# A change to a kernel

A Trainium2 kernel in Tile for eight cores. Each change is traced through the code before it is run; then its result is given, and at the end why.

## The inputs

From the reference program:

~~~python
D_MODEL = 1024
BATCH = 1
SEQ = 1024
DEPTH = 1
CONV_CH = D_MODEL // 2
CONV_K = 3
N_HEADS = 8
HEAD_DIM = (D_MODEL // 2) // N_HEADS
N_KV_HEADS = 2
GQA = N_HEADS // N_KV_HEADS
N_BRANCH = 3
CMP_BLOCK = 32
CMP_STRIDE = 16
CMP_HIDDEN = 256
SEL_BLOCK = 64
SEL_TOP = 16
WINDOW = 512
Q_BLOCK = 128
D_FF = ((8 * D_MODEL // 3 + 255) // 256) * 256
NORM_EPS = 1e-6
kernel_name = "hymba_conv_nsa_alibi_block"
_drawn_inputs = setup_float32
def setup_float32(seed: int = 0) -> dict:
    key = jax.random.key(0)
    ks = jax.random.split(key, 20)
    nrm = jax.random.normal
    d_in = sum(_proj_sizes())
    f = jnp.float32
    return {
        "x": nrm(ks[0], (BATCH, SEQ, D_MODEL), f),
        "norm1_g": 1.0 + 0.1 * nrm(ks[1], (DEPTH, D_MODEL), f),
        "w_in": nrm(ks[2], (DEPTH, D_MODEL, d_in), f) * D_MODEL ** -0.5,
        "conv_w": nrm(ks[3], (DEPTH, CONV_K, CONV_CH), f) * CONV_K ** -0.5,
        "k_cmp_pos": 0.1 * nrm(ks[4], (DEPTH, CMP_BLOCK, HEAD_DIM), f),
        "k_cmp_w1": nrm(ks[5], (DEPTH, CMP_BLOCK * HEAD_DIM, CMP_HIDDEN), f) * (CMP_BLOCK * HEAD_DIM) ** -0.5,
        "k_cmp_w2": nrm(ks[6], (DEPTH, CMP_HIDDEN, HEAD_DIM), f) * CMP_HIDDEN ** -0.5,
        "v_cmp_pos": 0.1 * nrm(ks[7], (DEPTH, CMP_BLOCK, HEAD_DIM), f),
        "v_cmp_w1": nrm(ks[8], (DEPTH, CMP_BLOCK * HEAD_DIM, CMP_HIDDEN), f) * (CMP_BLOCK * HEAD_DIM) ** -0.5,
        "v_cmp_w2": nrm(ks[9], (DEPTH, CMP_HIDDEN, HEAD_DIM), f) * CMP_HIDDEN ** -0.5,
        "gn_conv_g": 1.0 + 0.1 * nrm(ks[10], (DEPTH, CONV_CH), f),
        "gn_nsa_g": 1.0 + 0.1 * nrm(ks[11], (DEPTH, N_HEADS * HEAD_DIM), f),
        "w_out": nrm(ks[12], (DEPTH, CONV_CH + N_HEADS * HEAD_DIM, D_MODEL), f) * (CONV_CH + N_HEADS * HEAD_DIM) ** -0.5,
        "norm2_g": 1.0 + 0.1 * nrm(ks[13], (DEPTH, D_MODEL), f),
        "w_gate": nrm(ks[14], (DEPTH, D_MODEL, D_FF), f) * D_MODEL ** -0.5,
        "w_up": nrm(ks[15], (DEPTH, D_MODEL, D_FF), f) * D_MODEL ** -0.5,
        "w_down": nrm(ks[16], (DEPTH, D_FF, D_MODEL), f) * D_FF ** -0.5,
        "norm_f_g": 1.0 + 0.1 * nrm(ks[17], (D_MODEL,), f),
    }
def setup_float32(seed=0):
    import zlib
    import numpy as np
    out = dict(_drawn_inputs(seed))
    spreads = {}
    factors = {'k_cmp_pos': 8.0}
    for name, (base, spread) in spreads.items():
        noise = np.random.default_rng([zlib.crc32(name.encode()), seed]).standard_normal(out[name].shape)
        drawn = base * np.exp(spread * noise) if base else spread * noise
        out[name] = __import__('jax').numpy.asarray(drawn.astype(out[name].dtype))
    for name, factor in factors.items():
        out[name] = (out[name] * factor).astype(out[name].dtype)
    return out
def setup_inputs():
    return {k: jnp.asarray(v).astype(jnp.bfloat16) for k, v in setup_float32(0).items()}
~~~

## The kernel

This version passes the check below. Parts that the changes do not touch are left out, as marked.

~~~python
import numpy as np
import ml_dtypes
import concourse.bass as bass
from concourse import mybir
from concourse.libnrt import PhysicalAddress
from concourse.masks import make_identity
from concourse.replica_groups import get_dma_mask_from_physical, logical_to_physical_core_id
AF = mybir.ActivationFunctionType
ALU = mybir.AluOpType
AX = mybir.AxisListType
BF = mybir.dt.bfloat16
F32 = mybir.dt.float32
GROUPS = [list(range(8))]
# ... lines 14 to 31 left out
    to = logical_to_physical_core_id(base + arm.logical % 8, arm.node_id_4)
    return sum(bin(get_dma_mask_from_physical(logical_to_physical_core_id(base + r, arm.node_id_4), to)).count("1")
               for r in senders)
def _tables():
# ... lines 36 to 38 left out
    for h in range(8):
        s = 2.0 ** -(h + 1)
        qc[h] = np.stack([np.full(1024, s), np.full(1024, s), -s * 32.0 * (j // 32), -s * (j % 32)])
    ce = 16 * np.arange(63) + 31
    kcc = np.stack([np.ones(63), 32.0 * (ce // 32), ce % 32, np.ones(63), np.ones(63)])
    a = np.arange(128)
    mu = np.where(a[None, :] > a[:, None], NEG, 0.0)
    mw = np.where(a[None, :] <= a[:, None], NEG, 0.0)
    t = np.arange(1024)
    mc = np.where(ce[None, :] > t[:, None], NEG, 0.0)
    mcq = mc.reshape(8, 128, 63).transpose(1, 0, 2).reshape(128, 504)
    masks = np.concatenate([mu, mu.T, mw, mw.T, mcq], axis=1)
    hm = np.ones((8, 2))
    hm[0] = 0.0
    c = lambda v: np.ascontiguousarray(v).astype(ml_dtypes.bfloat16)
    return c(kc), c(qc), c(kcc), c(masks), c(mc.T), np.ascontiguousarray(hm).astype(np.float32)
def kernel(tc, ins, outs):
    nc = tc.nc
    out = outs[0]
    kc_np, qc_np, kcc_np, masks_np, mct_np, hm_np = _tables()
    t_kc = nc.inline_tensor(kc_np, name="t_kc")
    t_qc = nc.inline_tensor(qc_np, name="t_qc")
    t_kcc = nc.inline_tensor(kcc_np, name="t_kcc")
# ... lines 62 to 67 stand in the diff
    w_up = ins["w_up"][0].rearrange("(k p) c -> p k c", p=128)
    w_down = ins["w_down"][0].rearrange("(k p) c -> p k c", p=128)
    with tc.sbuf_pool(name="sb", bufs=1) as sb, tc.sbuf_pool(name="wk", bufs=2) as wk, \
            tc.psum_pool(name="pp", bufs=2) as pp:
        def ps_a(name, dt=F32, shape=None):
            return pp.tile(shape or [128, 512], dt, name=name, tag="pa", bufs=3)
        def ps_b(name, dt=F32, shape=None):
            return pp.tile(shape or [128, 512], dt, name=name, tag="pb", bufs=2)
        def ps_o(name, dt=F32, shape=None):
            return pp.tile(shape or [128, 512], dt, name=name, tag="po", bufs=1)
        def sml(name, dt=F32, shape=None):
            return pp.tile(shape or [128, 512], dt, name=name, tag="sml", bufs=1)
        def mid(name, dt=F32, shape=None):
            return pp.tile(shape or [128, 512], dt, name=name, tag="mid", bufs=1)
# ... lines 82 to 85 left out
        def hold(ins_, on, cls=DC.Sync):
            tc.add_manual_dep(ins_.ins, on.ins.name, mybir.DependencyInfo(cls, DR.DATA), reason="load order")
        def ld(dst, src, on=None):
            d = nc.sync.dma_start(out=dst, in_=src)
            if on is not None:
                hold(d, on)
            return d
# ... lines 93 to 95 left out
        warm = sb.tile([128, 512], BF, name="warm")
        nc.vector.memset(warm[:], 0.0)
# ... lines 98 to 100 left out
        nc.vector.memset(ones[:], 1.0)
        x_sb = sb.tile([128, 1024], BF, name="x_sb", tag="t8")
        ld(x_sb[:], ins["x"][0, bass.ds(pid * 128, 128), :])
        wkv = sb.tile([128, 8, 792], BF, name="wkv", tag="B")
        wq = wslot("wq", "A")
        for half in range(2):
            ld(wkv[:, half * 4:half * 4 + 4], w_in[:, half * 4:half * 4 + 4, 2048:2840])
        vec2 = sb.tile([44, 128], BF, name="vec2")
        ld(vec2[0:12, :], ins["conv_w"].rearrange("o k (r f) -> (o k r) f", f=128))
# ... lines 110 to 117 stand in the diff
        kas = {b: sb.tile([128, 1024], BF, name="ka" + b) for b in "sw"}
        kac = sb.tile([128, 63], BF, name="kac")
        for one in (*kas.values(), *qas.values(), kac):
            nc.vector.memset(one[64:128, :], 0.0)
        for b in "swc":
            ld(qas[b][65:69, :], t_qc[bass.ds(pid, 1)].rearrange("o r t -> (o r) t"))
        for b in "sw":
            ld(kas[b][64:69, :], t_kc[:, :])
        ld(kac[64:69, :], t_kcc[:, :])
        xh = sb.tile([2, 1024], BF, name="xh", tag="t2")
        hoff = nc.sync.snap((pid * 128 + 1022) % 1024)
        ld(xh[:], ins["x"][0, bass.ds(hoff, 2), :])
        hm = sb.tile([2, 1], F32, name="hm")
        ld(hm[:], t_hm[bass.ds(pid, 1), :].rearrange("o t -> t o"))
        vecs = sb.tile([24, 128], BF, name="vecs")
        nc.scalar.dma_start(out=vecs[0:8, :], in_=ins["norm1_g"].rearrange("o (r f) -> (o r) f", f=128))
        nc.scalar.dma_start(out=vecs[8:16, :], in_=ins["norm2_g"].rearrange("o (r f) -> (o r) f", f=128))
        nc.scalar.dma_start(out=vecs[16:20, :], in_=ins["gn_conv_g"].rearrange("o (r f) -> (o r) f", f=128))
        nc.scalar.dma_start(out=vecs[20:24, :], in_=ins["gn_nsa_g"].rearrange("o (r f) -> (o r) f", f=128))
        wact = sb.tile([128, 1], F32, name="wact")
        nc.scalar.activation(wact[:], warm[:, 0:1], AF.Exp)
        idt = sb.tile([128, 128], BF, name="idt")
        make_identity(nc, idt[:])
# ... lines 141 to 143 left out
        nc.gpsimd.memset(vac[:, 64:65], 1.0)
        w2 = {kind: sb.tile([32, 8, 64], BF, name="w2" + kind) for kind in ("k", "v")}
        masks = sb.tile([128, 1016], BF, name="masks")
        mU, mUT, mW, mWT = (masks[:, i * 128:(i + 1) * 128] for i in range(4))
        mC = masks[:, 512:1016]
        mCT = sb.tile([63, 1024], BF, name="mCT")
        def rstd(ss, n, width, name):
            ms = sb.tile([n, 1], F32, name=name + "_ms")
            nc.gpsimd.tensor_scalar(ms[:], ss, 1.0 / width, EPS, op0=ALU.mult, op1=ALU.add)
# ... lines 153 to 161 stand in the diff
        r1 = rstd(ss1[:], 128, 1024, "n1")
        u = sb.tile([128, 1024], BF, name="u", tag="t3")
        nc.vector.tensor_scalar(u[:], x_sb[:], r1[:], None, op0=ALU.mult)
        pv = sml("pv", BF, [128, 24])
        nc.tensor.transpose(pv[:], vecs[:], idt[0:24, 0:24])
        vT = sb.tile([128, 24], F32, name="vT")
        nc.vector.tensor_copy(vT[:], pv[:])
        g1T, g2T, gcT, gnT = vT[:, 0:8], vT[:, 8:16], vT[:, 16:20], vT[:, 20:24]
        uT = sb.tile([128, 8, 130], BF, name="uT")
        ptrs = [ps_a("ptr", BF, [128, 4, 128]) for _ in range(2)]
        for k in range(8):
            nc.tensor.transpose(ptrs[k // 4][:, k % 4], u[:, k * 128:(k + 1) * 128], idt[:])
        nc.vector.tensor_tensor(uT[:, 0:4, 2:130], ptrs[0][:], g1T[:, 0:4].unsqueeze(2).to_broadcast([128, 4, 128]), op=ALU.mult)
        for k in range(4, 8):
            nc.scalar.activation(uT[:, k, 2:130], ptrs[1][:, k - 4], AF.Copy, scale=g1T[:, k:k + 1])
# ... lines 177 to 181 left out
        for a in (2, 3, 0, 1):
            pk = ps_a("pk", F32, [128, 128])
# ... lines 184 to 197 left out
        with tc.collective(replica_groups=GROUPS, shared_outs=[ckr[:]], sems=1, stream="c") as cc:
            (s0,) = cc.sems
            cc.remote_dma_broadcast_einops(ckr[:], cx[:].rearrange("p a t -> p (a t)"), remote_sem=s0, repeat="R p f -> S p R f")
            cc.wait_inc(s0, 16, acquire=[ckr[:]])
# ... lines 202 to 219 left out
        for e in range(2):
            qxe = nc.scalar.activation(qx[:, 4 + e:8:2], pqs[1][e * 64:e * 64 + 64], AF.Copy, scale=0.125)
        vr = sb.tile([128, 8, 134], BF, name="vr")
        rt = lambda ap: ap.rearrange("p (r t) -> p r t", t=128)
        with tc.collective(replica_groups=GROUPS, shared_outs=[vr[:], qas["w"][:], kas["s"][:], kas["w"][:]], sems=4, stream="a") as cc:
            s0, s1, s2, s3 = cc.sems
            P2P = "R p S f -> S p R f"
            cc.remote_dma_broadcast_einops(rt(kas["s"][0:64, :]), kx[:, :, 0], remote_sem=s0, rearrange=P2P)
            cc.remote_dma_broadcast_einops(rt(kas["w"][0:64, :]), kx[:, :, 1], remote_sem=s1, rearrange=P2P)
            cc.remote_dma_broadcast_einops(vr[:], vx[:], remote_sem=s2, rearrange=P2P)
            cc.remote_dma_broadcast_einops(rt(qas["w"][0:64, :]), qx[:], remote_sem=s3, rearrange=P2P)
            cc.wait_inc(s0, 16, acquire=[kas["s"][:]])
            cc.wait_inc(s1, 16, acquire=[kas["w"][:]])
            cc.wait_inc(s2, 16, acquire=[vr[:]])
            xw = cc.wait_inc(s3, 16, acquire=[qas["w"][:]])
        pv2 = sml("pv2", BF, [128, 44])
        nc.tensor.transpose(pv2[:], vec2[:], idt[0:44, 0:44])
        cwT = sb.tile([128, 12], F32, name="cwT")
        nc.vector.tensor_copy(cwT[:], pv2[:, 0:12])
        posT = sb.tile([128, 32], BF, name="posT")
        nc.vector.tensor_copy(posT[:], pv2[:, 12:44])
# ... lines 241 to 262 stand in the diff
        def gelu():
            nc.vector.tensor_tensor(h2[:], hv[:], hv[:], op=ALU.mult)
            nc.vector.tensor_scalar(h3[:], h2[:], 0.044715, 1.0, op0=ALU.mult, op1=ALU.add)
            nc.vector.tensor_tensor(h2[:], h3[:], hv[:], op=ALU.mult)
            nc.scalar.activation(h3[:], h2[:], AF.Tanh, scale=GC)
# ... lines 268 to 278 stand in the diff
            rh = rstd(ssh[:], 2, 1024, "nh")
            rhm = sb.tile([2, 1], F32, name="rhm")
            nc.vector.tensor_tensor(rhm[:], rh[:], hm[:], op=ALU.mult)
            uh = sb.tile([2, 1024], BF, name="uh", tag="t1")
            nc.vector.tensor_scalar(uh[:], xh[:], rhm[:], None, op0=ALU.mult)
            return uh
        def halo2(uh):
            pth = sml("pth", BF, [128, 8, 2])
            for k in range(8):
                nc.tensor.transpose(pth[:, k], uh[:, k * 128:(k + 1) * 128], idt[0:2, 0:2])
            nc.vector.tensor_tensor(uT[:, :, 0:2], pth[:], g1T.unsqueeze(2).to_broadcast([128, 8, 2]), op=ALU.mult)
        def cmp_kv():
            pkc = sml("pkc", F32, [64, 63])
            for r in range(8):
                nc.tensor.matmul(pkc[:], w2["k"][:, r], hr[:, r, 0:63], start=r == 0, stop=r == 7)
            last = nc.vector.tensor_scalar(kac[0:64, :], pkc[:], 0.5, None, op0=ALU.mult)
            pvc = sml("pvc", F32, [63, 64])
            for r in range(8):
                nc.tensor.matmul(pvc[:], hr[:, r, 63:126], w2["v"][:, r], start=r == 0, stop=r == 7)
            nc.vector.tensor_scalar(vac[:, 0:64], pvc[:], 0.5, None, op0=ALU.mult)
            return last
        o_x = sb.tile([128, 2, 8, 64], BF, name="o_x", tag="t6")
        o_acc = sb.tile([128, 8, 64], F32, name="o_acc", tag="t2")
        gcol = {"s": 131, "w": 132, "c": 130}
        vcol = {"s": 0, "w": 65}
        def add_group(i0, b, po, mode):
            isl = slice(i0, i0 + 4)
            pos = wk.tile([128, 4, 65], F32, name="pos", bufs=2)
            nc.scalar.copy(pos[:], po[:])
            rec = wk.tile([128, 4], F32, name="rec", bufs=4)
            if b == "c":
                nc.vector.tensor_scalar(rec[:], pos[:, :, 64], 1e-30, None, op0=ALU.max)
                nc.vector.reciprocal(rec[:], rec[:])
            else:
                nc.vector.reciprocal(rec[:], pos[:, :, 64])
            cf = wk.tile([128, 4], F32, name="cf", bufs=4)
            nc.vector.tensor_tensor(cf[:], rec[:], vr[:, isl, gcol[b]], op=ALU.mult)
            cfb = cf[:].unsqueeze(2).to_broadcast([128, 4, 64])
            if mode == "first":
                nc.gpsimd.tensor_tensor(o_acc[:, isl], pos[:, :, 0:64], cfb, op=ALU.mult)
            elif mode == "mid":
                tmp = wk.tile([128, 4, 64], F32, name="tmp", bufs=2)
                nc.gpsimd.tensor_tensor(tmp[:], pos[:, :, 0:64], cfb, op=ALU.mult)
                nc.gpsimd.tensor_tensor(o_acc[:, isl], tmp[:], o_acc[:, isl], op=ALU.add)
            else:
                tmp = wk.tile([128, 4, 64], F32, name="tmp", bufs=2)
# ... lines 325 to 335 stand in the diff
            js = keys(b, i)
            n = len(js) * 128
            nch = (n + 511) // 512
            nm = wk.tile([128, 1], BF, name="nm", bufs=6)
            part = wk.tile([128, 2], F32, name="part", bufs=4) if nch > 1 else None
            for c in range(nch):
                c0, cw = c * 512, min(512, n - c * 512)
                k0 = js[0] * 128 + c0
                ps = ps_a("ps")
                extra = []
                if c == nch - 1:
                    extra.append((cw - 128, mU))
                if c == 0 and b == "w" and i >= 4:
                    extra.append((0, mW))
                for ei, (eo, em) in enumerate(extra):
# ... lines 351 to 362 stand in the diff
            nc.scalar.copy(qas[b][64:65, i * 128:(i + 1) * 128], pr[64:65, :])
        def stage_b(b, i):
            qt = qas[b][:, i * 128:(i + 1) * 128]
            js = keys(b, i)
            pe = wk.tile([128, 1024], BF, name="pe", tag="b2", bufs=6)
            probs[b, i] = pe
            for c in range(0, len(js), 4):
                jc = js[c:c + 4]
                pt = ps_b("pt")
                for jj, j in enumerate(jc):
                    em = mUT if j == i else (mWT if (b == "w" and j == i - 4) else None)
                    dst = pt[:, jj * 128:(jj + 1) * 128]
                    nc.tensor.matmul(dst, kas[b][:, j * 128:(j + 1) * 128], qt, start=True, stop=em is None)
                    if em is not None:
                        nc.tensor.matmul(dst, idt[:], em, start=False, stop=True)
                nc.scalar.activation(pe[:, c * 128:(c + len(jc)) * 128], pt[:, 0:len(jc) * 128], AF.Exp)
        def stage_c(b, i, po):
            js = keys(b, i)
            pe = probs[b, i]
            for jj, j in enumerate(js):
# ... lines 383 to 397 stand in the diff
        def conv_mm(c, bi):
            if bi == 0:
                conv_ps[c] = mid("pc", F32, [128, 390])
            nm_ = ("cc", "ch", "cb")[bi]
            for k in range(8):
                nc.tensor.matmul(conv_ps[c][:, bi * 130:bi * 130 + 130], wc[nm_][:, k, c * 128:(c + 1) * 128], uT[:, k, :], start=k == 0, stop=k == 7)
        def conv_ew(c):
            pc = conv_ps[c]
            ccs = wk.tile([128, 390], F32, name="ccs", tag="b2", bufs=6)
            nc.scalar.copy(ccs[:], pc[:])
            nc.vector.tensor_tensor(ccs[:, 130:260], ccs[:, 0:130], ccs[:, 130:260], op=ALU.mult)
            uu = ccs[:, 130:260]
            t0 = wk.tile([128, 3, 128], F32, name="t0", tag="b2", bufs=6)
            nc.vector.tensor_scalar(t0[:, 0], uu[:, 0:128], cwT[:, c:c + 1], None, op0=ALU.mult)
            for q in (1, 2):
                nc.vector.scalar_tensor_tensor(t0[:, q], uu[:, q:q + 128], cwT[:, 4 * q + c:4 * q + c + 1], t0[:, q - 1], op0=ALU.mult, op1=ALU.add)
            y = ccs[:, 0:128]
            nc.vector.tensor_tensor(y, t0[:, 2], ccs[:, 262:390], op=ALU.mult)
            nc.gpsimd.tensor_tensor(ysq[:, c], y, y, op=ALU.mult)
            nc.gpsimd.tensor_scalar(yg[:, c], y, gcT[:, c:c + 1], None, op0=ALU.mult)
        co = sb.tile([128, 1024], BF, name="co", tag="t1")
        rcs = []
        def conv_stat():
            pss = sml("pss", F32, [128, 1])
            for c in range(4):
                nc.tensor.matmul(pss[:], ysq[:, c], ones[:], start=c == 0, stop=c == 3)
            ssc = sb.tile([128, 1], F32, name="ssc")
            nc.vector.tensor_copy(ssc[:], pss[:])
            rcs.append(rstd(ssc[:], 128, 512, "nc"))
        def conv_out(d):
            pco = mid("pco")
            for c in range(4):
                nc.tensor.matmul(pco[:], yg[:, c], woc[:, c, d * 512:(d + 1) * 512], start=c == 0, stop=c == 3)
            nc.scalar.activation(co[:, d * 512:(d + 1) * 512], pco[:], AF.Copy, scale=rcs[0][:])
# ... lines 432 to 441 left out
        def cmp_max(hf):
            pr = sml("prc", F32, [65, 512])
            for i in range(4):
                nc.tensor.matmul(pr[64:65, i * 128:(i + 1) * 128], nmc[:, hf * 4 + i:hf * 4 + i + 1], idt[:], start=True, stop=True)
            nc.scalar.copy(qas["c"][64:65, hf * 512:hf * 512 + 512], pr[64:65, :])
        def cmp_b(hf):
            sl = slice(hf * 512, hf * 512 + 512)
            ptc = ps_b("ptc", F32, [63, 512])
            nc.tensor.matmul(ptc[:], kac[:], qas["c"][:, sl], start=True, stop=False, skip_group_check=True)
            nc.tensor.matmul(ptc[:], idt[0:63, 0:63], mCT[:, sl], start=False, stop=True, skip_group_check=True)
            nc.scalar.activation(pec[:, sl], ptc[:], AF.Exp)
        def cmp_c(hf, mode):
            po = ps_o("poc", F32, [128, 4, 65])
            for i in range(4):
                nc.tensor.matmul(po[:, i], pec[:, (hf * 4 + i) * 128:(hf * 4 + i + 1) * 128], vac[:], start=True, stop=True)
            add_group(hf * 4, "c", po, mode)
        units = [("w", i) for i in (7, 6, 5, 4)] + [("s", i) for i in (3, 2, 1, 0)] + \
                [("w", i) for i in (3, 2, 1, 0)] + [("s", i) for i in (4, 5, 6, 7)]
        pos_ = {}
        def do_c(n):
            b, i = units[n]
            if n % 4 == 0:
# ... lines 464 to 477 stand in the diff
            if n + 1 < 16:
                put_max(*units[n + 1])
            if n == 14:
# ... lines 481 to 490 stand in the diff
                ld(x2[:], ins["x"][0, bass.ds((pid // 2) * 256, 256), :].rearrange("(s p) d -> p s d", p=128))
                wgt = sb.tile([128, 8, 1408], BF, name="wgt")
                wut = sb.tile([128, 8, 1408], BF, name="wut")
                wds = [sb.tile([128, 4, 1024], BF, name="wd0", tag="A"), sb.tile([128, 4, 1024], BF, name="wd1", tag="B")]
                gf = sb.tile([128, 1024], BF, name="gf", tag="t3")
                for wt, wsrc in ((wgt, w_gate), (wut, w_up)):
                    ld(wt[:, :, 0:512], wsrc[:, :, 0:512])
            if n == 9:
# ... lines 499 to 512 stand in the diff
            if n == 13:
# ... lines 514 to 537 stand in the diff
        ov = o_r[:].rearrange("p s r f -> p s (r f)")
# ... lines 539 to 568 stand in the diff
                pu2 = ps_a("pu2", BF, [128, 4, 128])
                for k in range(4):
                    nc.tensor.transpose(pu2[:, k], u2[:, (hf * 4 + k) * 128:(hf * 4 + k + 1) * 128], idt[:])
                ks = slice(hf * 4, hf * 4 + 4)
                if hf:
                    nc.vector.tensor_tensor(u2T[:, ks, t * 128:(t + 1) * 128], pu2[:], g2T[:, ks].unsqueeze(2).to_broadcast([128, 4, 128]), op=ALU.mult)
                else:
                    for k in range(4):
                        nc.scalar.activation(u2T[:, k, t * 128:(t + 1) * 128], pu2[:, k], AF.Copy, scale=g2T[:, k:k + 1])
        act = sb.tile([128, 11, 256], BF, name="act")
        CH = ((0, 4), (4, 4), (8, 3))
        def gate_up(t, q):
            f0, nf = CH[q]
            tk = slice(t * 128, t * 128 + 128)
            cw = nf * 128
            pg = ps_a("pg")
            pu = ps_b("pu")
            for dst, wt in ((pg, wgt), (pu, wut)):
                for f in range(nf):
                    for k in range(8):
                        nc.tensor.matmul(dst[:, f * 128:(f + 1) * 128], wt[:, k, (f0 + f) * 128:(f0 + f + 1) * 128], u2T[:, k, tk], start=k == 0, stop=k == 7)
            th = wk.tile([128, 512], F32, name="th", tag="b2", bufs=6)
            nc.scalar.activation(th[:, 0:cw], pg[:, 0:cw], AF.Tanh, scale=0.5)
            sl_ = wk.tile([128, 512], F32, name="sl_", tag="b2", bufs=6)
            nc.vector.scalar_tensor_tensor(sl_[:, 0:cw], th[:, 0:cw], 1.0, pg[:, 0:cw], op0=ALU.add, op1=ALU.mult)
# ... lines 594 to 629 stand in the diff
                for arm in tc.SwitchCoreId([E.Pool], n=256):
                    r = arm.logical % 8
                    if r % 2 == t:
                        cc.remote_dma(allo[:, r // 2], fin[:], remote_sem=s0, **_to(arm, 0))
                    else:
                        cc.wait_entry_barrier(synchronizes=[allo[:]])
# ... lines 636 to 656 stand in the diff
        gate_up(1, 1)
        finish(0, mg)
        gate_up(1, 2)
        mg = down(1)
        finish(1, mg)
        order.__exit__(None, None, None)
~~~

## The check

Each version is built for the chip and then run in the instruction-level simulator with its race detector on. The run must end, and the outputs must be finite and agree with the reference within bounds. A version can fail by a data race, a semaphore race, a deadlock, NaN or inf, wrong values, a read of memory that it has not written, or a refusal by the build. The simulator fills memory that was never written with NaN and refuses most reads of bytes that still belong to an earlier tile. Tile gives a tile its slot at its first write; tiles of one tag take their slots in the order in which the code first writes them, while other ready work may be reordered; a deadlock over slots is found when the kernel is built.

## Change 1, to the kernel above

~~~diff
--- before.py
+++ after.py
@@ -62,6 +62,7 @@
     t_masks = nc.inline_tensor(masks_np, name="t_masks")
     t_mct = nc.inline_tensor(mct_np, name="t_mct")
     t_hm = nc.inline_tensor(hm_np, name="t_hm")
+    t_zero = nc.inline_tensor(np.zeros((1, 4096), ml_dtypes.bfloat16), name="t_zero")
     w_in = ins["w_in"][0].rearrange("(k p) c -> p k c", p=128)
     w_out = ins["w_out"][0].rearrange("(k p) c -> p k c", p=128)
     w_gate = ins["w_gate"][0].rearrange("(k p) c -> p k c", p=128)
@@ -110,8 +111,6 @@
         ld(vec2[12:28, :], ins["k_cmp_pos"].rearrange("o (r a) d -> (o r) (a d)", a=2))
         ld(vec2[28:44, :], ins["v_cmp_pos"].rearrange("o (r a) d -> (o r) (a d)", a=2))
         w1 = {kind: sb.tile([128, 16, 32], BF, name="w1" + kind) for kind in ("k", "v")}
-        for kind in ("k", "v"):
-            ld(w1[kind][:], ins[kind + "_cmp_w1"][0].rearrange("(j p) c -> p j c", p=128))
         for half in range(2):
             ld(wq[:, half * 4:half * 4 + 4], w_in[:, half * 4:half * 4 + 4, 1536:2048])
         qas = {b: sb.tile([128, 1024], BF, name="qa" + b) for b in "swc"}
@@ -153,9 +152,11 @@
             r = sb.tile([n, 1], F32, name=name + "_r")
             nc.gpsimd.tensor_tensor(r[:], ms[:], half_c[0:n], op=ALU.pow)
             return r
-        wps = mid("wps")
-        for _ in range(30):
-            nc.tensor.matmul(wps[:, 0:256], warm[:, 0:128], warm[:, 0:256], start=True, stop=True)
+        def keep_warm(n, w=256):
+            wps = mid("wps")
+            for _ in range(n):
+                nc.tensor.matmul(wps[:, 0:w], warm[:, 0:128], warm[:, 0:w], start=True, stop=True)
+        keep_warm(30)
         junk = sb.tile([128, 1024], BF, name="junk")
         ss1 = sb.tile([128, 1], F32, name="ss1")
         nc.scalar.activation(junk[:], x_sb[:], AF.Square, accum_out=ss1[:])
@@ -241,22 +242,24 @@
         for a in range(4):
             nc.vector.tensor_copy(ck[:, a], ckr[:, :, a * 64:a * 64 + 64])
         ckf = ck[:].rearrange("p a r t -> p a (r t)")
+        nc.gpsimd.tensor_copy(qas["s"][0:64, :], qas["w"][0:64, :])
+        nc.gpsimd.tensor_copy(qas["c"][0:64, :], qas["w"][0:64, :])
         cb = sb.tile([32, 2], F32, name="cb")
-        pb = ps_a("pb", F32, [32, 2])
-        for ki, kind in enumerate(("k", "v")):
-            for j in range(16):
-                nc.tensor.matmul(pb[:, ki:ki + 1], w1[kind][:, j], posT[:, ki * 16 + j:ki * 16 + j + 1], start=j == 0, stop=j == 15)
-        nc.vector.tensor_copy(cb[:], pb[:])
-        ph = ps_a("ph", F32, [32, 4, 63])
-        for ki, kind in enumerate(("k", "v")):
-            for j in range(16):
-                nc.tensor.matmul(ph[:, ki * 2:ki * 2 + 2], w1[kind][:, j], ckf[:, ki * 2:ki * 2 + 2, j:j + 497:8], start=j == 0, stop=j == 15)
         gt = [sb.tile([32, 4, 63], F32, name=f"gt{q}") for q in range(3)]
         hv, h2, h3 = gt
-        for ki in range(2):
-            nc.scalar.activation(hv[:, ki * 2:ki * 2 + 2], ph[:, ki * 2:ki * 2 + 2], AF.Identity, bias=cb[:, ki:ki + 1])
-        nc.gpsimd.tensor_copy(qas["s"][0:64, :], qas["w"][0:64, :])
-        nc.gpsimd.tensor_copy(qas["c"][0:64, :], qas["w"][0:64, :])
+        def bias_mm():
+            pb = sml("pb", F32, [32, 2])
+            for ki, kind in enumerate(("k", "v")):
+                for j in range(16):
+                    nc.tensor.matmul(pb[:, ki:ki + 1], w1[kind][:, j], posT[:, ki * 16 + j:ki * 16 + j + 1], start=j == 0, stop=j == 15)
+            nc.vector.tensor_copy(cb[:], pb[:])
+        def hidden_mm():
+            ph = mid("ph", F32, [32, 4, 63])
+            for ki, kind in enumerate(("k", "v")):
+                for j in range(16):
+                    nc.tensor.matmul(ph[:, ki * 2:ki * 2 + 2], w1[kind][:, j], ckf[:, ki * 2:ki * 2 + 2, j:j + 497:8], start=j == 0, stop=j == 15)
+            for ki in range(2):
+                nc.scalar.activation(hv[:, ki * 2:ki * 2 + 2], ph[:, ki * 2:ki * 2 + 2], AF.Identity, bias=cb[:, ki:ki + 1])
         hsb = sb.tile([32, 2, 2, 63], BF, name="hsb")
         hx = sb.tile([32, 8, 2, 63], BF, name="hx")
         hr = sb.tile([32, 8, 126], BF, name="hr")
@@ -268,11 +271,12 @@
         def gelu2():
             nc.vector.scalar_tensor_tensor(hsb[:].rearrange("p k h n -> p (k h) n"), h3[:], 1.0, hv[:], op0=ALU.add, op1=ALU.mult)
             for h in range(2):
-                nc.vector.tensor_copy(hx[:, 4 * h:4 * h + 4], hsb[:, :, h].unsqueeze(1).to_broadcast([32, 4, 2, 63]))
+                hxe = nc.vector.tensor_copy(hx[:, 4 * h:4 * h + 4], hsb[:, :, h].unsqueeze(1).to_broadcast([32, 4, 2, 63]))
             with tc.collective(replica_groups=GROUPS, shared_outs=[hr[:]], sems=1, stream="c") as cc:
                 (s0,) = cc.sems
                 cc.remote_dma_broadcast_einops(hr[:], hx[:].rearrange("p s k n -> p s (k n)"), remote_sem=s0, rearrange="R p S f -> S p R f")
                 cc.wait_inc(s0, 16, acquire=[hr[:]])
+            return hxe
         def halo():
             ssh = sb.tile([2, 1], F32, name="ssh")
             nc.scalar.activation(junk[0:2], xh[:], AF.Square, accum_out=ssh[:])
@@ -325,11 +329,13 @@
                 nc.vector.tensor_tensor(tmp[:], pos[:, :, 0:64], cfb, op=ALU.mult)
                 for t in range(2):
                     two = lambda ap: ap.unsqueeze(2).to_broadcast([128, 2, 2, 64])
-                    nc.vector.tensor_tensor(o_x[:, t, i0:i0 + 4].rearrange("p (a e) f -> p a e f", e=2),
-                                            two(tmp[:, t::2]), two(o_acc[:, i0 + t:i0 + 4:2]), op=ALU.add)
+                    done = nc.vector.tensor_tensor(o_x[:, t, i0:i0 + 4].rearrange("p (a e) f -> p a e f", e=2),
+                                                   two(tmp[:, t::2]), two(o_acc[:, i0 + t:i0 + 4:2]), op=ALU.add)
+                return done
         def keys(b, i):
             return list(range(0 if b == "s" else max(0, i - 4), i + 1))
         maxes = {}
+        amax = {}
         probs = {}
         def stage_a(b, i):
             qt = qas[b][:, i * 128:(i + 1) * 128]
@@ -351,12 +357,13 @@
                     nc.tensor.matmul(ps[:, eo:eo + 128], idt[:], em, start=ei == 0, stop=False, skip_group_check=True)
                 nc.tensor.matmul(ps[:, 0:cw], qt, kas[b][:, k0:k0 + cw], start=not extra, stop=True, skip_group_check=True)
                 if nch == 1:
-                    nc.vector.tensor_reduce(nm[:], ps[:, 0:cw], axis=AX.X, op=ALU.max, negate=True)
+                    last = nc.vector.tensor_reduce(nm[:], ps[:, 0:cw], axis=AX.X, op=ALU.max, negate=True)
                 else:
                     nc.vector.tensor_reduce(part[:, c:c + 1], ps[:, 0:cw], axis=AX.X, op=ALU.max, negate=True)
             if nch > 1:
-                nc.vector.tensor_tensor(nm[:], part[:, 0:1], part[:, 1:2], op=ALU.min)
+                last = nc.vector.tensor_tensor(nm[:], part[:, 0:1], part[:, 1:2], op=ALU.min)
             maxes[b, i] = nm
+            amax[b, i] = last
         def put_max(b, i):
             pr = sml("pr", F32, [65, 128])
             nc.tensor.matmul(pr[64:65, :], maxes[b, i][:], idt[:], start=True, stop=True)
@@ -383,15 +390,15 @@
                 nc.tensor.matmul(po[:, i % 4], pe[:, jj * 128:(jj + 1) * 128], vr[:, j, vcol[b]:vcol[b] + 65],
                                  start=jj == 0, stop=jj == len(js) - 1)
         wc = {}
-        ld(masks[:, 512:1016], t_masks[:, 512:1016], on=xw)
-        ld(mCT[:], t_mct[:, :])
         for kind in ("k", "v"):
-            ld(w2[kind][:], ins[kind + "_cmp_w2"][0].rearrange("(r p) c -> p r c", p=32))
-        for ci, nm_ in enumerate(("cc", "ch", "cb")):
+            ld(w1[kind][:], ins[kind + "_cmp_w1"][0].rearrange("(j p) c -> p j c", p=128), on=qxe)
+        CONV = (("cc", 512), ("ch", 1024), ("cb", 0))
+        for ci, (nm_, c0) in enumerate(CONV):
             wc[nm_] = wslot("w" + nm_, "CDE"[ci])
-            c0 = {"cb": 0, "cc": 512, "ch": 1024}[nm_]
-            for hf in range(2):
-                ld(wc[nm_][:, hf * 4:hf * 4 + 4], w_in[:, hf * 4:hf * 4 + 4, c0:c0 + 512])
+        def conv_loads(hf, on):
+            for nm_, c0 in CONV:
+                ld(wc[nm_][:, :, hf * 256:hf * 256 + 256], w_in[:, :, c0 + hf * 256:c0 + hf * 256 + 256], on=on)
+        conv_loads(0, None)
         yg = sb.tile([128, 4, 128], BF, name="yg")
         ysq = sb.tile([128, 4, 128], BF, name="ysq")
         conv_ps = {}
@@ -464,14 +471,14 @@
                 pos_[n // 4] = ps_o("po", F32, [128, 4, 65])
             stage_c(b, i, pos_[n // 4])
             if n % 4 == 3:
-                add_group(i // 4 * 4, b, pos_[n // 4], ("first", "first", "mid", "last")[n // 4])
+                return add_group(i // 4 * 4, b, pos_[n // 4], ("first", "first", "mid", "last")[n // 4])
         LA = 3
         stage_a(*units[0])
-        gelu()
+        keep_warm(4)
         stage_a(*units[1])
-        gelu2()
         put_max(*units[0])
         stage_a(*units[2])
+        bias_mm()
         for n in range(16):
             if n + LA < 16:
                 stage_a(*units[n + LA])
@@ -481,10 +488,22 @@
                 cmp_c(1, "mid")
             elif n >= 2:
                 do_c(n - 2)
+            if n == 0:
+                hidden_mm()
+            if n == 1:
+                gelu()
+            if n == 2:
+                hxe = gelu2()
+                ld(masks[:, 512:1016], t_masks[:, 512:1016], on=hxe)
+                ld(mCT[:], t_mct[:, :])
+                for kind in ("k", "v"):
+                    ld(w2[kind][:], ins[kind + "_cmp_w2"][0].rearrange("(r p) c -> p r c", p=32))
+                conv_loads(1, None)
+            if n == 7:
+                ldev = cmp_kv()
             if n == 4:
-                ldev = cmp_kv()
                 woc = wslot("woc", "F", [128, 4, 1024])
-                ld(woc[:], w_out[:, 0:4], on=ldev)
+                ld(woc[:], w_out[:, 0:4], on=amax[units[5]])
                 won = wslot("won", "G", [128, 4, 1024])
                 ld(won[:], w_out[:, 4:8])
                 x2 = sb.tile([128, 2, 1024], BF, name="x2")
@@ -499,14 +518,18 @@
                 cmp_a()
             if n in (11, 12):
                 cmp_max(n - 11)
+            if n == 0:
+                uh = halo()
             if n == 1:
-                uh = halo()
-            if n == 2:
                 halo2(uh)
-            if n >= 4:
-                conv_mm((n - 4) // 3, (n - 4) % 3)
-                if (n - 4) % 3 == 2:
-                    conv_ew((n - 4) // 3)
+            if 2 <= n < 14:
+                conv_mm((n - 2) // 3, (n - 2) % 3)
+                if (n - 2) % 3 == 2:
+                    conv_ew((n - 2) // 3)
+            if n == 14:
+                conv_stat()
+            if n == 15:
+                conv_out(0)
             stage_b(*units[n])
             if n in (12, 13):
                 cmp_b(n - 12)
@@ -514,24 +537,24 @@
                 cmp_c(0, "last")
             if n == 14:
                 do_c(12)
+            if n == 15:
+                conv_out(1)
         do_c(14)
-        conv_stat()
-        do_c(15)
-        conv_out(0)
-        conv_out(1)
+        o_done = do_c(15)
+        keep_warm(8, 512)
         o_r = sb.tile([128, 2, 8, 64], BF, name="o_r", tag="t7")
         co2 = sb.tile([128, 2, 1024], BF, name="co2", tag="t4")
         with tc.collective(replica_groups=GROUPS, shared_outs=[o_r[:], co2[:]], sems=3, stream="o") as cc:
             s0, s1, s2 = cc.sems
-            for t, st in ((0, s0), (1, s2)):
-                cc.remote_dma_broadcast_einops(o_r[:, t], o_x[:, t], remote_sem=st, rearrange="R p S f -> S p R f")
             for arm in tc.SwitchCoreId([E.Pool], n=256):
                 r = arm.logical % 8
                 for q in (r ^ 1, r):
                     cc.remote_dma(co2[:, r % 2], co[:], remote_sem=s1, **_to(arm, q))
+            for t, st in ((0, s0), (1, s2)):
+                cc.remote_dma_broadcast_einops(o_r[:, t], o_x[:, t], remote_sem=st, rearrange="R p S f -> S p R f")
+            cc.wait_inc(s1, 32, acquire=[co2[:]])
             cc.wait_inc(s0, 16, acquire=[o_r[:, 0]])
             cc.wait_inc(s2, 16, acquire=[o_r[:, 1]])
-            cc.wait_inc(s1, 32, acquire=[co2[:]])
         hb = sb.tile([128, 2, 1024], F32, name="hb", tag="E")
         nc.vector.tensor_tensor(hb[:, 0], co2[:, 0], x2[:, 0], op=ALU.add)
         nc.gpsimd.tensor_tensor(hb[:, 1], co2[:, 1], x2[:, 1], op=ALU.add)
@@ -539,30 +562,36 @@
         h = sb.tile([128, 2, 1024], F32, name="h", tag="F")
         u2T = sb.tile([128, 8, 256], BF, name="u2T", tag="t5")
         outp = {}
-        def out_proj(t):
-            ssn = sb.tile([128, 1], F32, name=f"ssn{t}")
-            sq = nc.scalar.activation(junk[:, 0:512], ov[:, t], AF.Square, accum_out=ssn[:])
-            pot = ps_a("pot", BF, [128, 4, 128])
-            for c in range(4):
-                nc.tensor.transpose(pot[:, c], ov[:, t, c * 128:(c + 1) * 128], idt[:])
-            oT = wk.tile([128, 4, 128], BF, name="oT")
-            nc.vector.tensor_tensor(oT[:], pot[:], gnT.unsqueeze(2).to_broadcast([128, 4, 128]), op=ALU.mult)
-            rn = rstd(ssn[:], 128, 512, f"nn{t}")
-            ss2 = sb.tile([128, 2], F32, name=f"ss2{t}")
-            for d in range(2):
-                ds_ = slice(d * 512, (d + 1) * 512)
-                pno = ps_b("pno")
+        def out_proj():
+            pots, oTs, rns = [], [], []
+            for t in range(2):
+                ssn = sb.tile([128, 1], F32, name=f"ssn{t}")
+                nc.scalar.activation(junk[:, 0:512], ov[:, t], AF.Square, accum_out=ssn[:])
+                rns.append(rstd(ssn[:], 128, 512, f"nn{t}"))
+                pot = ps_a("pot", BF, [128, 4, 128])
                 for c in range(4):
-                    nc.tensor.matmul(pno[:], oT[:, c], won[:, c, ds_], start=c == 0, stop=c == 3)
-                nc.vector.scalar_tensor_tensor(h[:, t, ds_], pno[:], rn[:], hb[:, t, ds_], op0=ALU.mult, op1=ALU.add)
-                nc.scalar.activation(junk[:, ds_], h[:, t, ds_], AF.Square, accum_out=ss2[:, d:d + 1])
+                    nc.tensor.transpose(pot[:, c], ov[:, t, c * 128:(c + 1) * 128], idt[:])
+                oT = wk.tile([128, 4, 128], BF, name="oT")
+                nc.vector.tensor_tensor(oT[:], pot[:], gnT.unsqueeze(2).to_broadcast([128, 4, 128]), op=ALU.mult)
+                oTs.append(oT)
+            ss2 = sb.tile([128, 4], F32, name="ss2")
+            for t in range(2):
+                for d in range(2):
+                    ds_ = slice(d * 512, (d + 1) * 512)
+                    pno = (ps_b, ps_b, sml, ps_o)[t * 2 + d]("pno")
+                    for c in range(4):
+                        nc.tensor.matmul(pno[:], oTs[t][:, c], won[:, c, ds_], start=c == 0, stop=c == 3)
+                    nc.vector.scalar_tensor_tensor(h[:, t, ds_], pno[:], rns[t][:], hb[:, t, ds_], op0=ALU.mult, op1=ALU.add)
+                    nc.scalar.activation(junk[:, ds_], h[:, t, ds_], AF.Square, accum_out=ss2[:, t * 2 + d:t * 2 + d + 1])
+            keep_warm(8, 512)
+            return ss2
+        def norm2(t, ss2):
             ss2s = sb.tile([128, 1], F32, name=f"ss2s{t}")
-            nc.vector.tensor_tensor(ss2s[:], ss2[:, 0:1], ss2[:, 1:2], op=ALU.add)
+            nc.vector.tensor_tensor(ss2s[:], ss2[:, 2 * t:2 * t + 1], ss2[:, 2 * t + 1:2 * t + 2], op=ALU.add)
             r2 = rstd(ss2s[:], 128, 1024, f"n2{t}")
             u2 = wk.tile([128, 1024], BF, name="u2", tag="b2", bufs=6)
             nc.vector.tensor_scalar(u2[:], h[:, t], r2[:], None, op0=ALU.mult)
             outp[t] = u2
-            return sq
         def u2_turn(t):
             u2 = outp[t]
             for hf in range(2):
@@ -594,36 +623,40 @@
             nc.vector.tensor_tensor(act[:, f0:f0 + nf, tk], sl_[:, 0:cw].rearrange("p (a b) -> p a b", b=128),
                                     pu[:, 0:cw].rearrange("p (a b) -> p a b", b=128), op=ALU.mult)
         gots = sb.tile([128, 2, 1024], BF, name="gots", tag="t9")
+        PIECES = ((0, 512), (512, 256), (768, 256))
         def down(t):
-            mine = wk.tile([128, 1024], F32, name="mine", tag="f4", bufs=2)
+            mine = wk.tile([128, 1024], F32, name="mine", tag="f4", bufs=3)
             part = wk.tile([128, 1024], BF, name="part_dn", tag="b2", bufs=6)
             tk = slice(t * 128, t * 128 + 128)
-            pds = [sml("pd"), mid("pd2")]
-            with tc.collective(replica_groups=GROUPS, shared_outs=[gots[:, t]], sems=2, stream=f"d{t}") as cc:
-                for d in range(2):
-                    ds_ = slice(d * 512, (d + 1) * 512)
+            pds = [sml("pd"), mid("pd2"), ps_o("pd3")]
+            with tc.collective(replica_groups=GROUPS, shared_outs=[gots[:, t]], sems=3, stream=f"d{t}") as cc:
+                for d, (c0, cw) in enumerate(PIECES):
+                    ds_ = slice(c0, c0 + cw)
+                    pd = pds[d][:, 0:cw]
                     for f in range(11):
-                        nc.tensor.matmul(pds[d][:], act[:, f, tk], wds[f // 4][:, f % 4, ds_], start=f == 0, stop=f == 10)
-                    nc.scalar.activation(part[:, ds_], pds[d][:], AF.Copy, scale=0.5)
-                    nc.vector.scalar_tensor_tensor(mine[:, ds_], pds[d][:], 0.5, h[:, t, ds_], op0=ALU.mult, op1=ALU.add)
+                        nc.tensor.matmul(pd, act[:, f, tk], wds[f // 4][:, f % 4, ds_], start=f == 0, stop=f == 10)
+                    nc.scalar.activation(part[:, ds_], pd, AF.Copy, scale=0.5)
+                    nc.vector.scalar_tensor_tensor(mine[:, ds_], pd, 0.5, h[:, t, ds_], op0=ALU.mult, op1=ALU.add)
                     for arm in tc.SwitchCoreId([E.Pool], n=256):
                         cc.remote_dma(gots[:, t, ds_], part[:, ds_], remote_sem=cc.sems[d], **_to(arm, arm.logical % 8 ^ 1))
-                for d in range(2):
-                    cc.wait_inc(cc.sems[d], 16, acquire=[gots[:, t, d * 512:(d + 1) * 512]])
+                for d, (c0, cw) in enumerate(PIECES):
+                    cc.wait_inc(cc.sems[d], 16, acquire=[gots[:, t, c0:c0 + cw]])
             return mine
         allos = [sb.tile([128, 4, 1024], BF, name=f"allo{t}", tag="CD"[t]) for t in range(2)]
         def finish(t, mine):
-            hf_ = wk.tile([128, 1024], F32, name="hf_", tag="f4", bufs=2)
-            ss3 = sb.tile([128, 2], F32, name=f"ss3{t}")
-            for d in range(2):
-                ds_ = slice(d * 512, (d + 1) * 512)
-                nc.vector.tensor_tensor(hf_[:, ds_], mine[:, ds_], gots[:, t, ds_], op=ALU.add)
-                nc.scalar.activation(junk[:, ds_], hf_[:, ds_], AF.Square, accum_out=ss3[:, d:d + 1])
+            hfg = wk.tile([128, 1024], F32, name="hfg", tag="f4", bufs=3)
+            ss3 = sb.tile([128, 3], F32, name=f"ss3{t}")
+            for d, (c0, cw) in enumerate(PIECES):
+                ds_ = slice(c0, c0 + cw)
+                nc.vector.tensor_tensor(mine[:, ds_], mine[:, ds_], gots[:, t, ds_], op=ALU.add)
+                nc.scalar.activation(junk[:, ds_], mine[:, ds_], AF.Square, accum_out=ss3[:, d:d + 1])
+                nc.vector.tensor_tensor(hfg[:, ds_], mine[:, ds_], gf[:, ds_], op=ALU.mult)
             ss3s = sb.tile([128, 1], F32, name=f"ss3s{t}")
-            nc.vector.tensor_tensor(ss3s[:], ss3[:, 0:1], ss3[:, 1:2], op=ALU.add)
+            nc.vector.tensor_reduce(ss3s[:], ss3[:], axis=AX.X, op=ALU.add)
             r3 = rstd(ss3s[:], 128, 1024, f"n3{t}")
             fin = wk.tile([128, 1024], BF, name="fin", tag="b2", bufs=6)
-            nc.vector.scalar_tensor_tensor(fin[:], hf_[:], r3[:], gf[:], op0=ALU.mult, op1=ALU.mult)
+            nc.vector.tensor_scalar(fin[:, 0:576], hfg[:, 0:576], r3[:], None, op0=ALU.mult)
+            nc.scalar.activation(fin[:, 576:1024], hfg[:, 576:1024], AF.Copy, scale=r3[:])
             allo = allos[t]
             with tc.collective(replica_groups=GROUPS, shared_outs=[allo[:]], sems=1, stream=f"g{t}") as cc:
                 (s0,) = cc.sems
@@ -636,21 +669,22 @@
                     if r == 0:
                         cc.wait_inc(s0, _landed(arm, range(t, 8, 2)), acquire=[allo[:]])
             nc.sync.dma_start(out=out[0].rearrange("(r s p) f -> s p r f", p=128, s=2)[t], in_=allo[:])
-        got_o = out_proj(0)
-        out_proj(1)
         for c0, cw in ((512, 512), (1024, 384)):
             for wt, wsrc in ((wgt, w_gate), (wut, w_up)):
-                ld(wt[:, :, c0:c0 + cw], wsrc[:, :, c0:c0 + cw], on=got_o if c0 == 512 else None)
+                ld(wt[:, :, c0:c0 + cw], wsrc[:, :, c0:c0 + cw], on=o_done if c0 == 512 else None)
+        ss2 = out_proj()
+        norm2(0, ss2)
+        u2_turn(0)
+        norm2(1, ss2)
         wds.append(sb.tile([128, 4, 1024], BF, name="wd2", tag="G"))
         for q in range(3):
             ld(wds[q][:, 0:min(4, 11 - 4 * q)], w_down[:, 4 * q:min(11, 4 * q + 4)])
         ld(gf[:], ins["norm_f_g"][:].partition_broadcast(128))
-        u2_turn(0)
+        for t in range(2):
+            ld(allos[t][:].rearrange("p r f -> p (r f)"), t_zero[0].partition_broadcast(128))
         gate_up(0, 0)
         u2_turn(1)
         gate_up(0, 1)
-        for t in range(2):
-            nc.vector.memset(allos[t][:], 0.0)
         gate_up(0, 2)
         mg = down(0)
         gate_up(1, 0)
~~~

### Trace

1. Hunks in order, no judgement.
- `t_zero`: a DRAM constant [1, 4096] bf16.
- `w1` loads leave the early sync queue. `keep_warm(n, w)` wraps the `wps` matmuls in tag `mid`.
- `bias_mm` (tag `sml`) and `hidden_mm` (tag `mid`) replace inline code that used tag `pa`. The two `qas` copies move up.
- `gelu2` returns `hxe`, `add_group` returns `done`, and `amax` stores the last reduce.
- `w1` is loaded with `on=qxe`. Conv weights load in column halves; masks, `mCT`, `w2` and the second half load at n == 2.
- Loop: `hidden_mm` at 0, `gelu` at 1, `gelu2` at 2, `cmp_kv` at 7, halo at 0 and 1, conv at 2 to 13, `conv_stat` at 14, `conv_out` at 15.
- Collective "o": `co2` goes first.
- `out_proj` is merged over t and `norm2` split off. `down` has three pieces and three semaphores, and `f4` has three buffers.
- `finish` works in place on `mine` and writes `hfg`. `allos` are zeroed by DMA.

2. `w1`: does `bias_mm` read it before it is written? The load `ld(w1[kind][:], ..., on=qxe)` stands in code before `stage_a(*units[0])`, and `bias_mm()` comes after `stage_a(*units[2])`. Tile sees the write first. `qxe` is the ScalarE write of `qx`, which needs `wq`, queued earlier on sync. No load ahead of it waits on its result, so it closes.

3. Conv halves. `conv_mm(c)` reads columns c*128 to c*128+128. Half 0 fills 0:256 (c = 0, 1) and half 1 fills 256:512 (c = 2, 3). The trips are n = 2 -> c 0, bi 0; n = 7 -> c 1, bi 2; n = 8 -> c 2, bi 0; n = 13 -> c 3, bi 2. `conv_loads(1, None)` is issued at n == 2, ahead of n = 8. Every column has a writer; `CONV` keeps the old offsets cc 512, ch 1024, cb 0.

4. Halo. `halo2(uh)` at n == 1 writes `uT[:, :, 0:2]`; the first `conv_mm` is at n = 2. `uh` has tag t1, shared with `co`, first written at n = 15. `xh` has t2, shared with `o_acc`, first written by the group ending in do_c(3) at n = 5. Both follow the last halo reads.

5. Tag `mid`, one bank. In the printed lines, first writes run: `wps`(30), `wps`(4), `ph` at n = 0, `pc` at 2, 5, 8, 11, `pco` twice at 15, `wps`, `wps` in `out_proj`, `pd2` twice. Does any holder stay live across the next? `ph` is read by the two Identity activations in the same call. Each `pc` ends at `conv_ew`, n = 4, 7, 10, 13, one trip before the next `pc`. The three groups in a `pc` bank are sequential; the Trainium skill's PSUM page says `first_mm` clears bits, not data, so finished groups keep their sums. No cycle here.

6. Tag `sml`. After `pv` and `pv2` come `pr`, `pb`, `pr` each trip, `pth` at 1, `pkc`/`pvc` at 7, `prc` at 11 and 12, `pss` at 14, then one `pno`, then `pd`. Each is written and drained within one call. Tag `po`: group 2 ends with do_c(11) at n = 13, then `poc` (n = 13), `poc` (n = 14), group 3 from do_c(12) to do_c(15), then `pno`, `pd3`. No overlap in code order.

7. Compressed branch. `cmp_kv` at n = 7 needs `hr` (collective at n = 2) and `w2` (load at n = 2). `cmp_a()` stands under `if n == 9:`, so `kac` and `vac` are written before it. `masks[:, 512:1016]` and `mCT` are queued at n = 2. The 0:512 part of masks is loaded in lines left out; the removed line touched only 512:1016 as well.

8. Sync queue for deadlock. `masks` waits on `hxe`; `hxe` needs `hv`, hence `w1`, which is ahead. At n = 4 `woc` waits on `amax[units[5]]`; stage_a(units[7]) has already run, so the key ("s", 2) exists. Then the `wgt`/`wut` remainder waits on `o_done`. Does do_c(15) return an instruction? 15 % 4 == 3, mode "last", and `return done` sits in that branch, so yes. `o_done` needs masks, `mCT`, `w2` and conv-free attention, all ahead. `wd2` (tag G) waits for the `won` reads in `out_proj`, which need x2, `co2` and `o_r`; nothing behind it. The queue drains.

9. Tag b2, six buffers. At n = 14 do_c(12) runs after stage_b(14), so three `pe` are live (12, 13, 14); `ccs` and `t0` of the last conv ended at 13. At n = 4 `ccs`, `t0` and `pe` 3 and 4 fit beside. `u2` tiles follow. Six suffice.

10. Collective "o". Each core sends `co` to r^1 and itself, so `co2` receives two transfers and `wait_inc(s1, 32)` has only those increments; s0 and s2 remain separate at 16. Sources: `co` is complete after `conv_out(1)`, traced before the collective. Only issue order changes, identically on every core.

11. `out_proj`. `pot` takes two of three `pa` buffers, `oT` the two of `wk`. The `pno` take pb, pb, sml, po: four separate banks. `ss2` columns are 0,1 for t = 0 and 2,3 for t = 1; `norm2` reads 2t and 2t+1. `wps` in `mid` touches none of these banks.

12. `down`. Pieces (0,512), (512,256), (768,256) cover 1024. Each has its bank (`sml`, `mid`, `po`) and semaphore, one peer sending, wait 16 each; the acquire slices match.

13. Tag f4, three buffers: `mine`0, `hfg`0, `mine`1, `hfg`1. `mine`0 is finished in `finish(0)`, before `hfg`1 needs a slot. Growth is 4 KiB per partition; the full total cannot be formed from the printed lines.

14. `finish`. The in-place add reads and writes equal offsets. `hfg` = sum times `gf`; `fin` columns 0:576 on VectorE and 576:1024 on ScalarE are disjoint and complete, both scaled by `r3`. `ss3` has three columns, reduced over X. The result equals the former product up to rounding.

15. `allos`. Is the zero ordered before a peer's data? It is traced before the collective naming `allo` in `shared_outs`, the place the memset held, and Tile tracks DMA writes also. The source is 4096 elements, the destination 4*1024. Tags C and D were last read by `conv_mm` at n = 13.

16. Weighing: the riskiest new access is the DMA zero of `allos` beside remote writes, closed by its trace position before the `shared_outs=[allo[:]]` collective. Next is SBUF space, which grows by one f4 buffer. No step produced a failure, so the forecast is that it passes.

Verdict before the run: it passes the check (chance of passing: 85 in 100).

### Result

The version passed the check.

## Why change 1 passed

A near version read memory that it had not written, or went out of bounds:

~~~text
concourse.bass_interp.WorkerFailure: Worker process crashed during simulation: 1 (exit code 1), 2 (exit code 1), 3 (exit code 1), 4 (exit code 1), 5 (exit code 1), 6 (exit code 1), 7 (exit code 1), 8 (exit code 1)
Worker 1 raised RuntimeError: Attempt to read data for sbuf tensor qas_127 (id: 15) accessed memory that's partially uninitialized
(The other workers' errors are in this exception's `raised`, and on stderr.)
~~~

From that version to this one:

~~~diff
--- before.py
+++ after.py
@@ -243,4 +243,6 @@
             nc.vector.tensor_copy(ck[:, a], ckr[:, :, a * 64:a * 64 + 64])
         ckf = ck[:].rearrange("p a r t -> p a (r t)")
+        nc.gpsimd.tensor_copy(qas["s"][0:64, :], qas["w"][0:64, :])
+        nc.gpsimd.tensor_copy(qas["c"][0:64, :], qas["w"][0:64, :])
         cb = sb.tile([32, 2], F32, name="cb")
         gt = [sb.tile([32, 4, 63], F32, name=f"gt{q}") for q in range(3)]
~~~

The easiest place to break is the pair of Pool copies that this change lifts from below the Identity activations to just after `ckf`. Rows 0 to 63 of `qas["s"]` and `qas["c"]` have no other writer in the printed lines. The memset covers `one[64:128, :]`, the load `qas[b][65:69, :]`, and the maxima row 64; the collective fills only `qas["w"][0:64, :]`. The two `tensor_copy` lines carry those rows from `qas["w"]` to the others.

Both stand after the collective that announces `acquire=[qas["w"][:]]`, so they wait for the peers' data, and before the first use. `units[4]` is `("s", 3)`, so its `stage_a` runs at n = 1 and multiplies all 128 rows of `qas["s"]`. `cmp_b` reads `qas["c"]` later.

The near version differs only by lacking these two lines. Its run says that data read for `qas_127` was "partially uninitialized". That fits a tile with rows 64 to 127 set and rows 0 to 63 never written. The message does not name the reader, but it does name the tile: `name="qa" + b` gives the name `qas` to `qas["s"]` alone, and the first read of that tile in the printed lines is in the `stage_a` of `("s", 3)`. The deciding rule, that most reads of unwritten bytes are refused, this tile's among them, comes from the message and the check; the missing writer comes from the code. In the earlier kernel the same copies stood lower, still ahead of every reader.

On a chip. No chip run of this version is shown, and a pass in the simulator leaves that open.

The trace in hindsight. The forecast was right, but no step tested what the near run exposes: step 1 notes "The two `qas` copies move up" and nothing asks who else writes those rows.

Step 15 is false twice. "Tags C and D were last read by `conv_mm` at n = 13": C (`cc`) is last read at n = 11 and D (`ch`) at n = 12; n = 13 reads `cb`, tag E. "the place the memset held": the memset stood after `gate_up(0, 1)`, the zeroing DMA stands before `gate_up(0, 0)`.

Step 8 holds in one detail by order and not by data: the `won` reads in `out_proj` need `o_r` through `oT`, and `x2` and `co2` enter as data only through `hb` after the matmuls, but the VectorE add that writes `hb[:, 0]` from them stands ahead of the `oT` multiply in VectorE's fixed order. Step 7 rested on left-out lines for the 0:512 part of masks. Step 13 left the space total open; the build settles that it fits. The run also met no slot deadlock, which steps 5, 6, 8 and 9 argued.

To carry over. When a change deletes an inline block and rebuilds it as helper functions, check that each line which was merely standing among the moved ones still appears, and that every row range of a tile later read whole keeps a writer before its first reader.
